# A change to a kernel

A Trainium2 kernel in Tile. Each change is traced through the code before it is run; then its result is given, and at the end why.

## The inputs

From the reference program:

~~~python
D_MODEL = 1024
BATCH = 1
SEQ = 512
DEPTH = 1
N_META = 16
GRID_W = 64
NA_WIN_ROWS = 8
NA_WIN_COLS = 16
NA_HEADS = 8
NA_HEAD_DIM = 64
NA_WIDTH = NA_HEADS * NA_HEAD_DIM
GLA_HEADS = 4
GLA_DK = 64
GLA_DV = 128
GLA_KW = GLA_HEADS * GLA_DK
GLA_VW = GLA_HEADS * GLA_DV
GLA_GATE_RANK = 16
GLA_GATE_TAU = 16.0
GLA_CHUNK = 64
MIX_WIDTH = NA_WIDTH + GLA_VW
IN_COLS = 3 * NA_WIDTH + 2 * GLA_KW + 2 * GLA_VW + 2 * GLA_GATE_RANK
D_FF = 2816
CONV_W = 3
RMS_EPS = 1e-6
HEAD_DIM = 64
ATTN_Q_HEADS = D_MODEL // (2 * HEAD_DIM)
ATTN_KV_HEADS = ATTN_Q_HEADS // 4
ATTN_GROUP = ATTN_Q_HEADS // ATTN_KV_HEADS
ATTN_WIDTH = ATTN_Q_HEADS * HEAD_DIM
KV_WIDTH = ATTN_KV_HEADS * HEAD_DIM
WINDOW = 128
BLOCK = 128
ROPE_THETA = 500000.0
ROT_DIM = HEAD_DIM // 4
RWKV_HEADS = D_MODEL // (2 * HEAD_DIM)
RWKV_WIDTH = RWKV_HEADS * HEAD_DIM
DECAY_RANK = 64
ICLR_RANK = 64
GATE_RANK = 128
N_BRANCH = 2
D_FF_2 = 4 * D_MODEL
PLE_DIM = 256
NORM_EPS = 1e-6
GN_EPS = 64e-5
O_Q = 0
def setup_inputs(seed=0):
    out = dict(first_inputs(seed))
    for name, value in second_inputs(seed + 1).items():
        if name != "x":
            out[name + "_2"] = value
    return out
def setup_inputs(seed=0):
    import zlib
    import numpy as np
    out = dict(_drawn_inputs(seed))
    spreads = {}
    factors = {'ffn_conv_b': 3.225,
     'norm_mix_2': 3.439,
     'q_norm_2': 8.0,
     'k_norm_2': 8.0,
     'sink_2': 8.0,
     'w2_2': 6.412,
     'k_k_2': 38.4,
     'k_a_2': 4.629,
     'lnx_w_2': 43.816,
     'lnx_b_2': 64.0,
     'norm_ple_2': 200.0,
     'norm_ffn_2': 8.0,
     'p_2': 6.623,
     'w_ple_gate_2': 8.0,
     'w_ple_2': 6.61}
    for name, (base, spread) in spreads.items():
        noise = np.random.default_rng([zlib.crc32(name.encode()), seed]).standard_normal(out[name].shape)
        drawn = base * np.exp(spread * noise) if base else spread * noise
        out[name] = __import__('jax').numpy.asarray(drawn.astype(out[name].dtype))
    for name, factor in factors.items():
        out[name] = (out[name] * factor).astype(out[name].dtype)
    return out
~~~

## The kernel

This version passes the check below. Parts that the changes do not touch are left out, as marked.

~~~python
from contextlib import ExitStack
import numpy as np
import concourse.bass as bass
import concourse.tile as tile
from concourse import mybir
F32 = mybir.dt.float32
F32R = mybir.dt.float32r
AF = mybir.ActivationFunctionType
ALU = mybir.AluOpType
AX = mybir.AxisListType
PSUM = bass.MemoryType.PSUM
DRAM = bass.MemoryType.DRAM
D = 1024
S = 512
NM = 16
T = NM + S
DFF = 2816
OFF = 12
TF = T - OFF
# ... lines 20 to 28 left out
        for ks, kc in kchunks:
# ... lines 30 to 63 left out
_SRC = {"w_qkv_2": "w_in_2"}
def _pack_w(w, groups, kchunks, rows=None):
    if rows is not None:
        w = w[rows]
    parts = []
    for cols in groups:
        wc = w[:, cols]
        for ks, kc in kchunks:
            b = wc[128 * ks:128 * (ks + kc)].reshape(kc, 128, len(cols))
            parts.append(np.ascontiguousarray(b.transpose(1, 0, 2)).ravel())
    return np.concatenate(parts)
# ... lines 75 to 81 stand in the diff
    _VOFF[_n] = _o
    _o += _c
NV = _o
def _consts():
    f = np.float32
    i = np.arange(128)
    same = (i[:, None] // 64) == (i[None, :] // 64)
    le = (i[:, None] <= i[None, :])
    ge = (i[:, None] >= i[None, :])
    c = {}
    c["ident"] = np.eye(128, dtype=f)
# ... lines 93 to 96 left out
    na = np.zeros((3, 128, 272), f)
# ... lines 98 to 100 left out
    for t, (q0, w0) in enumerate(((0, 0), (16, 8), (48, 32))):
        cq, ck = q0 + ci[:, None], w0 + j[None, :]
        cs = np.clip(cq - 8, 0, 48)
        na[t, :, :256] = np.where((ck >= cs) & (ck < cs + 16), 0.0, BIG)
    c["namask"] = na.transpose(1, 0, 2).reshape(128, 816)
    i6 = np.arange(64)
    for n, rv in (("rmask_f", False), ("rmask_b", True)):
        tok = 63 - i6 if rv else i6
        before = (lambda s_, t_: s_[:, None] > t_[None, :]) if rv else (lambda s_, t_: s_[:, None] < t_[None, :])
# ... lines 110 to 123 left out
_COFF, _NC = {}, [0, 0]
# ... lines 125 to 129 left out
class Ker:
    def __init__(self, tc, ins, dump=None):
        self.tc, self.nc, self.ins = tc, tc.nc, ins
        self.es = ExitStack()
        self.dump = dump or (lambda *a: None)
    def pool(self, name, bufs=1, space=None, es=None):
        kw = {} if space is None else {"space": space}
        return (es or self.es).enter_context(self.tc.tile_pool(name=name, bufs=bufs, **kw))
    def setup(self):
# ... lines 139 to 146 left out
        self.eps = self.cp.tile([128, 1], F32, name="eps")
# ... lines 148 to 152 left out
        self.ident = self.c("ident")
# ... lines 154 to 156 left out
    def v(self, n, i=0):
        o = _VOFF[n] + i
        return self.vec[:, o:o + 1]
# ... lines 160 to 164 left out
    def split(self, hi, lo, src, gain=None, eng=None):
        nc = self.nc
        if gain is None:
            a = nc.scalar.activation(hi, src, AF.Copy)
            v = (eng or nc.vector).tensor_tensor(lo, src, hi, ALU.subtract)
            return [a, v]
        else:
            nc.scalar.activation(hi, src, AF.Copy, scale=gain)
            nc.vector.scalar_tensor_tensor(lo, src, gain, hi, ALU.mult, ALU.subtract)
# ... lines 174 to 180 left out
    def gemm(self, name, hi, lo, splits, cb, pp, rng=None, krng=None, nb=2, each=False, tag="g", late=0):
# ... lines 182 to 196 left out
        for gi in (rng if rng is not None else range(len(plan))):
# ... lines 198 to 202 left out
            if each:
                ps = [pp.tile([128, 512], F32, tag="g", name=f"ps_{name}_{gi}_{s0}") for s0, s1 in splits]
            else:
                pw = pp.tile([128, len(splits), 512], F32, tag=tag, name=f"ps_{name}_{gi}", bufs=nb)
                ps = [pw[:, si] for si in range(len(splits))]
            for off, ks, kc in chunks:
                wh, wl = self.wload(name, off, kc, ncol)
                for k in range(kc):
                    kk = ks + k - k0
                    for pi, (a, b) in enumerate(((wh, hi), (wh, lo), (wl, hi))):
                        bk = b[kk // 4][:, kk % 4] if isinstance(b, tuple) else b[:, kk]
                        for si, (s0, s1) in enumerate(splits):
                            mm = nc.tensor.matmul(
                                ps[si][:ncol, :s1 - s0], a[:, k, :], bk[:, s0:s1],
                                start=(ks == k0 and k == 0 and pi == 0),
                                stop=(ks + k == kend - 1 and pi == 2))
            self.marks.append(self.last + [mm])
            cb(gi, ps if each else pw)
    def part(self, name, gi, ci, ps, hi, lo, s0, s1, first):
        nc = self.nc
        ncol, chunks = _PLANS[name][0][gi]
        off, ks, kc = chunks[ci]
        wh, wl = self.wload(name, off, kc, ncol)
        for k in range(kc):
            kk = ks + k
            for n, (a, b) in enumerate(((wh, hi), (wh, lo), (wl, hi))):
                nc.tensor.matmul(ps[:ncol, :s1 - s0], a[:, k, :], b[kk // 4][:, kk % 4, s0:s1],
                                 start=first and k == 0 and n == 0, stop=not first and k == kc - 1 and n == 2)
    def gemm_outer(self, name, hi, lo, splits, cb, pp, rng):
        nc = self.nc
        plan = _PLANS[name][0]
        for gi in rng:
            ncol, chunks = plan[gi]
            ws = [self.wload(name, off, kc, ncol) + [ks] for off, ks, kc in chunks]
            kn = sum(c[2] for c in chunks)
            for si, (s0, s1) in enumerate(splits):
                ps = pp.tile([128, 512], F32, tag="g", name=f"ps_{name}_{gi}_{si}")
                n = 0
                for wh, wl, ks in ws:
                    for k in range(wh.shape[1]):
                        kk = ks + k
                        for a, b in ((wh, hi), (wh, lo), (wl, hi)):
                            bk = b[kk // 4][:, kk % 4] if isinstance(b, tuple) else b[:, kk]
# ... lines 246 to 252 stand in the diff
            r = pool.tile([128, n], F32, tag="rs_r", name=name + "_r", bufs=1)
        nb = -(-n // 128)
        while n % nb or (n > 512 and nb % 2):
            nb += 1
        bs = n // nb
        ps = pp.tile([128, 512], F32, tag="s", name=f"{name}_ps")
        for i in range(nb):
            for j, a in enumerate(accs):
# ... lines 261 to 267 stand in the diff
            ps = pp.tile([128, 512], F32, tag="s", name=f"{name}_pr{a}")
            for i in range(step):
                nc.tensor.matmul(ps[:, bs * i:bs * i + bs], rc[:, a + i:a + i + 1].to_broadcast([bs, 128]), self.ident[:bs, :bs],
                                 start=True, stop=True)
            nc.scalar.activation(r[:, bs * a:bs * (a + step)], ps[:, :bs * step], AF.Copy)
        return r
    def block1(self, emit):
        nc, tc, ins = self.nc, self.tc, self.ins
        ap, cp = self.ap, self.cp
        ident = self.ident
        es0 = ExitStack()
# ... lines 279 to 281 left out
        pn_ = self.pool("pn", 3, PSUM, esp)
        ps_ = self.pool("ps", 2, PSUM, esp)
# ... lines 284 to 286 left out
        x0T = ins["x0T"]
        u_hi, u_lo = self.act8("u")
        acc = [n0.tile([128, T], F32, name=f"acc0{i}") for i in range(2)]
        rs = nrm.tile([128, T], F32, tag="rs_r", name="rs0")
        rsq = nrm.tile([128, T], F32, tag="rs_acc", name="rsq")
        splits = [(0, 272), (272, 528)]
        def load_x(k):
            xk = n0.tile([128, T], F32, tag="xk", name=f"xk{k}", bufs=3)
            nc.sync.dma_start(xk, x0T[:, k, :])
            self.split(u_hi[k // 4][:, k % 4, :], u_lo[k // 4][:, k % 4, :], xk, self.v("norm_mix_pre", k))
            if k == 0:
                return xk
            if k < 2:
                nc.scalar.activation(acc[k], xk, AF.Square)
            else:
                sq = n0.tile([128, T], F32, tag="rs_sq", name=f"sq0_{k}", bufs=2)
                nc.scalar.activation(sq, xk, AF.Square)
                (nc.gpsimd, nc.vector)[k % 2].tensor_tensor(acc[k % 2], acc[k % 2], sq, ALU.add)
        first = (0, 1, 3)
        pf = [[pl.tile([128, 512], F32, tag=tg, name=f"ps_first{g}_{i}") for i, (pl, tg) in enumerate(((pg, "g"), (pn_, "n")))] for g in first]
        for h in range(2):
# ... lines 308 to 315 left out
            for k in range(4 * h, 4 * h + 4):
                if k > 0:
                    load_x(k)
                for (ncol, wh, wl), pp in zip(ws, pf):
                    for n, (a, b) in enumerate(((wh, u_hi), (wh, u_lo), (wl, u_hi))):
                        for (s0, s1), p in zip(splits, pp):
                            nc.tensor.matmul(p[:ncol, :s1 - s0], a[:, k % 4, :], b[h][:, k % 4, s0:s1], start=(k == 0 and n == 0), stop=(k == 7 and n == 2))
            if h == 0:
                nc.sync.dma_start(self.cst[0], ins["cst"])
        self.cst.append(nrm.tile([128, _NC[1]], F32, name="cst1"))
        nc.sync.dma_start(self.cst[1], ins["cst1"])
        self.rstd_fin(acc, T, None, ps_, "rs0", rs)
        nc.scalar.activation(rsq, rs, AF.Copy, scale=-0.125)
# ... lines 329 to 331 left out
        na = self.pool("na", 2, None, es2)
        ON = na.tile([128, 4, 512], F32, name="ON", bufs=1)
        es1 = ExitStack()
        gl = self.pool("gla", 1, None, es1)
        zT = gl.tile([33, T], F32, name="zT")
        nc.gpsimd.memset(zT[32:33, :], 1.0)
        up = gl.tile([33, 512], F32, name="up")
        nc.sync.dma_start(up, ins["gla_up"])
        qg, kg = {}, {}
        Vg = gl.tile([128, 4, 512], F32, name="Vg")
        Vgm = gl.tile([16, 512], F32, name="Vgm")
        sg = gl.tile([128, 4, T], F32, name="sg")
        ggh = gl.tile([128, 1], F32, name="ggh")
        nc.vector.tensor_scalar(ggh, self.v("gla_out_gain"), 0.5, None, ALU.mult)
        cur = {}
        def cb_gla(gi, si, ps):
            s0, s1 = splits[si]
            n = s1 - s0
            gi, j = (gi + 1) // 2, (gi + 1) % 2
            f = 2 * (gi - 3) + j if gi < 5 else 2 * (gi - 5) + j
            if gi == 0:
                nc.vector.tensor_tensor(zT[:32, s0:s1], ps[:32, :n], rs[:32, s0:s1], ALU.mult)
            elif gi == 1:
                if si == 0:
                    qg[j] = gl.tile([128, T], F32, tag="qg", name=f"qg{j}")
                nc.vector.scalar_tensor_tensor(qg[j][:, s0:s1], ps[:, :n], 0.125, rs[:, s0:s1], ALU.mult, ALU.mult)
            elif gi == 2:
                if si == 0:
                    kg[j] = gl.tile([128, T], F32, tag="kg", name=f"kg{j}")
# ... lines 361 to 367 stand in the diff
                    pt = pg.tile([128, 4, 128], F32, tag="g", name=f"pvt{f}")
                    for i in range(4):
                        nc.tensor.transpose(pt[:, i, :], vT[:, 16 + 128 * i:144 + 128 * i], ident)
                    nc.scalar.activation(Vg[:, :, 128 * f:128 * f + 128], pt, AF.Copy)
                    pm = pg.tile([128, 512], F32, tag="g", name=f"pvm{f}")
                    nc.tensor.transpose(pm[:16, :128], vT[:, 0:16], ident)
# ... lines 374 to 380 stand in the diff
                nc.vector.scalar_tensor_tensor(sg[:, f, s0:s1], sg[:, f, s0:s1], 1.0, gT[:, s0:s1], ALU.add, ALU.mult)
        tri = [self.c("tri_f"), self.c("tri_b")]
        gm = self.c("gmask").rearrange("p (d t) -> p d t", d=2)
        TT = [(128, 16 + 128 * i) for i in range(4)] + [(16, 0)]
        upv = up.rearrange("p (d h) -> p d h", d=2)
        def gla(p):
            las = []
            for i, (m, o) in enumerate(TT):
                px = ps_.tile([128, 512], F32, tag="s", name=f"pla{p}{i}")
                pxv = px[:m, :256].rearrange("p (d h) -> p d h", d=2)
                nc.tensor.matmul(pxv, zT[:, o:o + m], upv[:, :, 128 * p:128 * p + 128], start=True, stop=True)
                la = gl.tile([128, 256], F32, tag="SS", name=f"la{p}{i}", bufs=9)
                t1 = gl.tile([128, 256], F32, tag="KEt", name=f"lat{p}{i}", bufs=5)
                nc.scalar.activation(t1[:m], px[:m, :256], AF.Abs)
                nc.vector.tensor_scalar(la[:m], px[:m, :256], 0.0, None, ALU.min)
                las.append((la, t1))
            for (la, t1), (m, o) in zip(las, TT):
                last = nc.scalar.activation(t1[:m], t1[:m], AF.Exp, scale=-1.0)
            with tc.issue_after(last.ins):
                for (la, t1), (m, o) in zip(las, TT):
                    nc.scalar.activation(t1[:m], t1[:m], AF.Ln, bias=1.0)
            for (la, t1), (m, o) in zip(las, TT):
                nc.vector.tensor_tensor(la[:m], la[:m], t1[:m], ALU.subtract)
            las = [x[0] for x in las]
            QS = [gl.tile([128, T], F32, tag=f"QS{h}", name=f"QS{p}{h}") for h in range(2)]
            KI = [gl.tile([128, T], F32, tag=f"KI{h}", name=f"KI{p}{h}") for h in range(2)]
            KE = [gl.tile([128, T], F32, tag=f"KE{h}", name=f"KE{p}{h}") for h in range(2)]
            DEC = gl.tile([128, 2, 9], F32, tag="DEC", name=f"DEC{p}")
            for d in range(2):
                pb = ps_.tile([128, 512], F32, tag="s", name=f"pb{p}{d}")
                pbm = ps_.tile([128, 512], F32, tag="s", name=f"pbm{p}{d}")
                cs = slice(128 * d, 128 * d + 128)
# ... lines 413 to 420 stand in the diff
                nc.scalar.activation(iE[:, :16], pbm[:, :16], AF.Exp, scale=-1.0 / 16)
# ... lines 422 to 431 stand in the diff
            KEt = []
            for i, (m, o) in enumerate(TT):
                pt = ps_.tile([128, 2, 128], F32, tag="s", name=f"pke{p}{i}")
                for d in range(2):
                    nc.tensor.transpose(pt[:m, d, :], KE[d][:, o:o + m], ident)
                t = gl.tile([128, 2, 128], F32, tag="KEt", name=f"KEt{p}{i}", bufs=5)
                nc.scalar.activation(t[:m], pt[:m], AF.Copy)
                KEt.append(t)
            SS = [gl.tile([128, 2, 128], F32, tag="SS", name=f"SS{p}{c}", bufs=9) for c in range(9)]
            nc.gpsimd.memset(SS[0][:, 0, :], 0.0)
            nc.gpsimd.memset(SS[8][:, 1, :], 0.0)
            hh = [slice(64 * e, 64 * e + 64) for e in range(2)]
            vcs = [slice(256 * p + 128 * e, 256 * p + 128 * e + 128) for e in range(2)]
            for i in range(8):
                for d, c in ((0, i), (1, 8 - i)):
                    if d == 0 or i == 0:
                        pd = ps_.tile([128, 2, 128], F32, tag="s", name=f"pds{p}{i}{d}")
# ... lines 449 to 456 left out
                    nc.vector.scalar_tensor_tensor(SS[cn][:, d, :], SS[c][:, d, :], DEC[:, d, c:c + 1], pd[:, d, :], ALU.mult, ALU.add)
            ssq = gl.tile([128, 5, 2], F32, tag="gss", name=f"gss{p}")
            nc.gpsimd.memset(ssq, 1.0)
            ons = []
            for i, (m, o) in enumerate(TT):
                on = gl.tile([128, 2, 128], F32, tag="KEt", name=f"gon{p}{i}", bufs=5)
                for e in range(2):
                    am = gl.tile([128, 2, 128], F32, tag="am", name=f"am{p}{i}{e}", bufs=2)
                    at = gl.tile([128, 128], F32, tag="at", name=f"at{p}{i}{e}", bufs=4)
                    pa = ps_.tile([128, 2, 128], F32, tag="s", name=f"pa{p}{i}{e}")
                    for d in range(2):
                        nc.tensor.matmul(pa[:m, d, :m], KI[d][hh[e], o:o + m], QS[d][hh[e], o:o + m], start=True, stop=True)
                    nc.vector.tensor_tensor(am[:m, :, :m], pa[:m, :, :m], gm[:m, :, :m], ALU.mult)
                    nc.vector.tensor_tensor(at[:m, :m], am[:m, 0, :m], am[:m, 1, :m], ALU.add)
                    po = ps_.tile([128, 128], F32, tag="s", name=f"po{p}{i}{e}")
                    V = Vg[:, i, vcs[e]] if i < 4 else Vgm[:, vcs[e]]
                    nc.tensor.matmul(po[:m], at[:m, :m], V, start=True, stop=False)
                    for cc in range(2 if i < 4 else 1):
                        r, c = (hh[cc], 1 + 2 * i + cc) if i < 4 else (slice(0, 16), 0)
                        n = min(m, 64)
                        for d in range(2):
                            nc.tensor.matmul(po[r], QS[d][hh[e], o + n * cc:o + n * cc + n], SS[c][hh[e], d, :], start=False, stop=d == 1)
                    nc.scalar.activation(on[:m, e, :], po[:m], AF.Square, accum_out=ssq[:m, i, e:e + 1])
                    nc.vector.tensor_copy(on[:m, e, :], po[:m])
                ons.append(on)
            nc.scalar.activation(ssq, ssq, AF.Sqrt, bias=self.eps, scale=1.0 / 128)
            nc.vector.reciprocal(ssq, ssq)
            cur["on"] = ons, ssq
        def gla_out(p):
            HP = slice(2 * p, 2 * p + 2)
            ons, ssq = cur["on"]
            for i, (m, o) in enumerate(TT):
                on = ons[i]
                nc.vector.tensor_tensor(on[:m], on[:m], ssq[:m, i].rearrange("p (h o) -> p h o", o=1).to_broadcast([m, 2, 128]), ALU.mult)
                pt = ps_.tile([128, 2, 128], F32, tag="s", name=f"pot{p}{i}")
                for e in range(2):
                    nc.tensor.transpose(pt[:, e, :m], on[:m, e, :], ident[:m, :m])
                y = gl.tile([128, 2, 128], F32, tag="gy", name=f"gy{p}{i}", bufs=1)
                nc.vector.scalar_tensor_tensor(y[:, :, :m], pt[:, :, :m], ggh, sg[:, HP, o:o + m], ALU.mult, ALU.mult)
                self.split(mixg[0][:, HP, o:o + m], mixg[1][:, HP, o:o + m], y[:, :, :m])
# ... lines 497 to 533 stand in the diff
                        pt = pg.tile([128, 4, 128], F32, tag="g", name=f"pvw{p}{hf}")
                        for i in range(4):
                            ct, b = 2 * hf + i // 2, i % 2
# ... lines 537 to 586 stand in the diff
            tc.cur_priority -= n * 1000000
        gemm = lambda cb, *g: self.gemm_outer("w_in", u_hi, u_lo, splits, cb, pg, g)
        triple = lambda p: range(13 + 3 * p, 16 + 3 * p)
        qg[0] = gl.tile([128, T], F32, tag="qg", name="qg0")
        kg[0] = gl.tile([128, T], F32, tag="kg", name="kg0")
        dst = (zT[:32], qg[0], kg[0])
        for i, (s0, s1) in enumerate(splits):
            for t, p in zip(dst, pf):
                o, x = t[:, s0:s1], p[i][:t.shape[0], :s1 - s0]
                (nc.vector.tensor_copy(o, x) if i else nc.scalar.activation(o, x, AF.Copy))
        nc.vector.tensor_tensor(zT[:32], zT[:32], rs[:32], ALU.mult)
        nc.vector.scalar_tensor_tensor(qg[0], qg[0], 0.125, rs, ALU.mult, ALU.mult)
        nc.vector.tensor_tensor(kg[0], kg[0], rs, ALU.mult)
# ... lines 600 to 615 left out
        pl = self.pool("ple", 1, None, es2)
        pp = pl.tile([128, 2, S], F32, name="pp")
        nc.sync.dma_start(pp, ins["pT"])
        p_hi, p_lo = [pl.tile([128, 2, S], F32R, name="p" + x) for x in ("_hi", "_lo")]
        self.split(p_hi, p_lo, pp)
        def cb_p(k, ps):
            t = pl.tile([128, S], F32, tag="pe", name=f"ple{k}", bufs=2)
            nc.scalar.activation(t, ps[0], AF.Copy)
            nc.sync.dma_start(self.pled[k], t)
        tc.cur_priority += 3000000
        self.gemm("w_ple_2", p_hi, p_lo, [(0, S)], cb_p, pg, each=True)
# ... lines 627 to 634 stand in the diff
            psm = ps_.tile([128, 4, 16], F32, tag="s", name=f"psm{e}")
            rr = slice(64 * e, 64 * e + 64)
            for p in range(4):
                nc.tensor.matmul(psm[:16, p, :], QM[rr, p, :], KM[rr, p, :], start=True, stop=True)
            nc.scalar.activation(pmq.rearrange("q (p e) k -> q p e k", e=2)[:, :, e, :], psm[:16], AF.Copy)
        mm_ = na2.tile([16, 8, 1], F32, name="mm_")
        msum = na2.tile([16, 8, 1], F32, name="msum")
        nc.vector.tensor_reduce(mm_, pmq, AX.X, ALU.min)
        nc.vector.tensor_tensor(pmq, pmq, mm_.to_broadcast([16, 8, 16]), ALU.subtract)
        nc.scalar.activation(pmq, pmq, AF.Exp, scale=-1.0)
        nc.vector.tensor_reduce(msum, pmq, AX.X, ALU.add)
        nc.vector.reciprocal(msum, msum)
# ... lines 647 to 679 stand in the diff
            self.dump("mixg_" + nn, mixg[i])
        esp.close()
        pg = self.pool("pgf", 6, PSUM, es0)
        ps_ = self.pool("psf", 2, PSUM, es0)
        fp = self.pool("ffn", 2, None, es0)
        nr2 = self.pool("nr2", 1, None, es0)
        h1 = fp.tile([128, 8, TF], F32, name="h1", bufs=1)
        mx = fp.tile([128, 8, TF], F32, name="mixs", bufs=1)
        HT = TF // 2
        sp1 = [(OFF, OFF + HT), (OFF + HT, T)]
        sp2 = [(0, HT), (HT, TF)]
# ... lines 691 to 694 left out
        fa, fb = self.act4("fa"), [fp.tile([128, 4, T], F32R, name="fb" + x, bufs=1) for x in ("_hi", "_lo")]
        f_hi, f_lo = zip(fa, fb)
        f_hi, f_lo = [tuple(t[:, :, :TF] for t in x) for x in (f_hi, f_lo)]
        def sumsq(acc, x, first, name, late):
            n = x.shape[-1]
            if first:
                nc.scalar.activation(acc, x, AF.Square)
            else:
                sq = nr2.tile([128, T], F32, tag="rs_sq", name="sq_" + name, bufs=2)
                nc.scalar.activation(sq[:, :n], x, AF.Square)
                eng = nc.vector if late else nc.gpsimd
                eng.tensor_tensor(acc, acc, sq[:, :n], ALU.add)
        def mix_half(a):
            s0, s1 = sp2[a]
            def cb(k, ps):
                nc.scalar.activation(mx[:, k, s0:s1], ps[0][:, :HT], AF.Copy)
                sumsq(acc1[:, s0:s1], mx[:, k, s0:s1], k == 0, f"m{k}{a}", True)
            self.gemm("w_o", (mixn[0], mixg[0]), (mixn[1], mixg[1]), [sp1[a]], cb, pg, each=True, late=0 if a else 6)
        def post_half(a):
            s0, s1 = sp2[a]
            self.rstd_fin(acc1[:, s0:s1], HT, nrm, ps_, f"rs1{a}", r1[:, s0:s1])
            for k in range(8):
                xk = nr2.tile([128, T], F32, tag="xk", name=f"xk2_{k}{a}", bufs=2)[:, :HT]
                nc.sync.dma_start(xk, x0T[:, k, OFF + s0:OFF + s1])
                nc.gpsimd.tensor_tensor(mx[:, k, s0:s1], mx[:, k, s0:s1], r1[:, s0:s1], ALU.mult)
                nc.vector.scalar_tensor_tensor(h1[:, k, s0:s1], mx[:, k, s0:s1], self.v("norm_mix_post", k), xk, ALU.mult, ALU.add)
# ... lines 721 to 732 left out
        st = {}
# ... lines 734 to 736 left out
        def cb_ffn(gi, ps, halves=sp2):
# ... lines 738 to 764 left out
        H = S // 2
# ... lines 766 to 786 left out
    def block2_pre(self):
# ... lines 788 to 793 left out
        self.rs = self.cp.tile([128, S], F32, name="rsh")
# ... lines 795 to 815 left out
    def front(self, pg, ps_):
        nc = self.nc
        H = S // 2
# ... lines 819 to 842 left out
    def block2(self, out):
        nc, tc, ins = self.nc, self.tc, self.ins
        ident, v, c = self.ident, self.v, self.c
        es0 = ExitStack()
        pg = self.pool("pg2", 2, PSUM, es0)
        ps_ = self.pool("ps2", 2, PSUM, es0)
# ... lines 849 to 855 left out
        rs = self.rs
# ... lines 857 to 863 left out
        WA = rk.tile([128, S], F32, name="WA")
        GL = self.hacc
# ... lines 866 to 876 left out
        both = ((nc.scalar.activation, (AF.Copy,)), (nc.vector.tensor_copy, ()))
        ev = lambda e, o, i: both[e][0](o, i, *both[e][1])
        H = [slice(64 * e, 64 * e + 64) for e in range(2)]
# ... lines 880 to 882 left out
        R, Kt, V, gate = {}, {}, {}, {}
# ... lines 884 to 891 left out
        def shift(gi, z, eng=nc.vector):
            if gi < 2:
                mi, dst = 12 + gi, (WA, GL)[gi]
            else:
                p, j = (gi - 2) // 3, (gi - 2) % 3
                mi = (4 + p, p, 8 + p)[j]
                dct, nm, bf = ((Kt, "zk", 1), (R, "zr", 1), (V, "zv", 2))[j]
                dst = dct[p] = rk.tile([128, S], F32, tag=nm, name=f"{nm}{p}", bufs=bf)
# ... lines 900 to 915 left out
        def prep(p):
            st = {}
# ... lines 918 to 935 left out
            sq = tmp(f"ksq{p}")
# ... lines 937 to 943 left out
            nb = tmp(f"knb{p}")
# ... lines 945 to 952 left out
            for d in range(2):
# ... lines 954 to 967 left out
                iE = rk.tile([128, S], F32, tag="iEr", name=f"iEr{p}{d}", bufs=1)
# ... lines 969 to 988 left out
                for hf in ((0, 1), (1, 0))[d]:
# ... lines 990 to 993 left out
                    for e in range(2):
                        rr = slice(64 * e, 64 * e + 64)
                        pp = ps_.tile([128, 4, 128], F32, tag="s", name=f"pP{p}{d}{hf}{e}")
# ... lines 997 to 1001 left out
                for e in range(2):
                    for b in range(2):
                        r0 = 64 * (1 - e) + 32 * b
# ... lines 1005 to 1031 left out
        def finish(p, st, u, PCs, XH, LF, M, pool=pa_, tag="a"):
# ... lines 1033 to 1039 left out
            for e in range(2):
                for b in range(2):
                    r0 = 64 * (1 - e) + 32 * b
                    nc.sync.dma_start(M[e][r0:r0 + 32, :, :, 32 * b:32 * b + 32].rearrange("p d c t -> p (d c) t"), sv[e, :, b].rearrange("u s t -> s u t"))
            AXt = LF[:, 0:16, :].rearrange("p (d c) t -> p d c t", d=2)
            R = [slice(64 * (1 - e), 64 * (1 - e) + 32) for e in range(2)]
            Q = [slice(64 * (1 - e) + 32, 64 * (1 - e) + 64) for e in range(2)]
# ... lines 1047 to 1064 left out
        def chain(p, st, u, PCs, XH, LF, M):
# ... lines 1066 to 1085 left out
            for s in range(8):
# ... lines 1087 to 1093 left out
                if s > 0:
# ... lines 1095 to 1097 left out
                    w0, w = w, rk.tile([128, 2, 64], F32, tag="w", name=f"w{p}{s}", bufs=2)
# ... lines 1099 to 1128 left out
                    Sn = rk.tile([128, 2, 64], F32, tag="S", name=f"S{p}{s}", bufs=2)
# ... lines 1130 to 1141 left out
            sq = yt.rearrange("p (c v) -> p c v", c=8)
# ... lines 1143 to 1149 left out
            for e in range(2):
                rr = slice(64 * e, 64 * e + 64)
                for a in range(2):
                    nc.vector.tensor_tensor(YT[64 * a:64 * a + 64, :, rr], Yp[rr, a], sp[rr, a].to_broadcast([64, 4, 64]), ALU.mult)
            pt = pc_.tile([128, 4, 128], F32, tag="y", name=f"pyt{p}")
# ... lines 1155 to 1165 left out
        QT = self.ap.tile([128, 4, 512], F32, tag="act4", name="QT", bufs=6)
        KV = self.ap.tile([128, 2112], F32, tag="act4", name="KV", bufs=6)
        KVv = KV[:, :1024].rearrange("p (i c) -> p i c", i=4)
        def qkv():
            for gi, (ncol, chunks) in enumerate(_PLANS["w_qkv_2"][0]):
# ... lines 1171 to 1179 left out
                for i in range(4):
                    if gi < 2:
                        ov = QT[:, i, :].rearrange("p (j g d) -> p g j d", j=4, g=2)[:, gi]
# ... lines 1183 to 1187 left out
        def qknorm():
            cosv = c("cos").rearrange("p (i o d) -> p i o d", i=4, o=1)
            sinv = c("sin").rearrange("p (i o d) -> p i o d", i=4, o=1)
            for i in range(4):
                for nm, X, H, go in (("q", QT[:, i].rearrange("p (h d) -> p h d", h=8), 8, 0),
                                     ("k", KVv[:, i, 0:128].rearrange("p (h d) -> p h d", h=2), 2, 64)):
                    jk = tmp(f"jk{nm}{i}", "ft")
                    jv = jk[:, :64 * H].rearrange("p (h d) -> p h d", h=H)
                    nc.scalar.activation(jv, X, AF.Square)
                    ss = b2.tile([128, H, 1], F32, tag="ss" + nm, name=f"ss{nm}{i}", bufs=2)
# ... lines 1198 to 1211 left out
        def attention(fp):
# ... lines 1213 to 1234 left out
            pTs = [m2[:, 384 * i:384 + 384 * i] for i in range(4)]
            n_ = 0
            for n in range(4):
# ... lines 1238 to 1240 left out
                nm = b2.tile([128, 8], F32, tag="nm", name=f"nm{n}", bufs=2)
                sm = b2.tile([128, 8], F32, tag="asm", name=f"asm{n}", bufs=2)
                for j in range(4):
                    pSs = []
                    for g in range(2):
                        rr = slice(64 * g, 64 * g + 64)
# ... lines 1247 to 1250 left out
                    for g, pS in enumerate(pSs):
                        h, col = 4 * g + j, 2 * j + g
                        s, pT = sn[n_ % 5][:, :128 * nk], pTs[n_ % 4][:, :128 * nk]
# ... lines 1254 to 1260 left out
                        po = pS[:, 384:448]
# ... lines 1262 to 1296 left out
        st = prep(0)
# ... lines 1298 to 1300 left out
        st = prep(1)
# ... lines 1302 to 1304 left out
        st = prep(2)
# ... lines 1306 to 1308 left out
        st = prep(3)
# ... lines 1310 to 1342 left out
        acc = fp.tile([128, S], F32, tag="rs_acc", name="acc4", bufs=1)
# ... lines 1344 to 1351 left out
        def half(hf):
# ... lines 1353 to 1394 left out
        st = {}
# ... lines 1396 to 1400 left out
    def sqacc(self, acc, x, first, pool, name, n=TF):
# ... lines 1402 to 1404 left out
        else:
            sq = pool.tile([128, T], F32, tag="rs_sq", name="sq_" + name, bufs=2)
# ... lines 1407 to 1442 left out
def build(nc, arrays, out):
    ins = {k: nc.dram_tensor(f"in_{k}", a.shape, F32, kind="ExternalInput").ap() for k, a in arrays.items()}
# ... lines 1445 to 1461 left out
~~~

## The check

Each version is built for the chip and then run in the instruction-level simulator with its race detector on. The run must end, and the outputs must be finite and agree with the reference within bounds. A version can fail by a data race, a semaphore race, a deadlock, NaN or inf, wrong values, a read of memory that it has not written, or a refusal by the build. The simulator fills memory that was never written with NaN and refuses most reads of bytes that still belong to an earlier tile. Tile gives a tile its slot at its first write; tiles of one tag take their slots in the order in which the code first writes them, while other ready work may be reordered; a deadlock over slots is found when the kernel is built. The race detector takes semaphore waits and drains, with what follows from them, as order. Queue order serves between TensorE's matmuls and transposes, except in the row-tile case below; on another engine it does not order a compute instruction's write after an earlier compute instruction's read, whatever the distance. It also counts as data races, when nothing orders them, two engines on one PSUM bank and 32-partition quadrant, reads included; two matmuls from different row tiles of one tiling mode into one bank and quadrant; and two Pool instructions in which different Q7 cores both read or both write the same 16 partitions, the cores being counted from each operand's start partition. A wait on an engine's compute instruction covers its earlier compute instructions. Most reads of SBUF or PSUM bytes last written under another tensor's name are refused, padding included.

## Change 1, to the kernel above

~~~diff
--- before.py
+++ after.py
@@ -75,7 +75,7 @@
 _VEC = [("norm_mix_pre", 8), ("gla_out_gain", 1), ("norm_mix_post", 8), ("norm_ffn_pre", 8),
         ("ffn_conv_w", 132), ("ffn_conv_b", 44), ("norm_ffn_post", 8), ("norm_mix_2", 8), ("shift_mu_2", 14),
         ("a0_2", 8), ("k_k_2", 4), ("k_a_2", 4), ("r_k_2", 8), ("lnx_w_2", 4), ("lnx_b_2", 4),
-        ("norm_ffn_2", 8), ("norm_ple_2", 8)]
+        ("norm_ffn_2", 8), ("norm_ple_2", 8), ("na_out_gain", 4)]
 _VOFF = {}
 _o = 0
 for _n, _c in _VEC:
@@ -246,7 +246,7 @@
                             nc.tensor.matmul(ps[:ncol, :s1 - s0], a[:, k, :], bk[:, s0:s1], start=(n == 0), stop=(n == 3 * kn - 1))
                             n += 1
                 cb(gi, si, ps)
-    def rstd_fin(self, acc, n, pool, pp, name, r=None, rc=None):
+    def rstd_fin(self, acc, n, pool, pp, name, r=None, rc=None, scale=1.0):
         nc = self.nc
         accs = acc if isinstance(acc, list) else [acc]
         if r is None:
@@ -261,7 +261,7 @@
                 nc.tensor.matmul(ps[:bs, i:i + 1], a[:, bs * i:bs * i + bs], self.onesd[:, 0:1], start=j == 0, stop=j == len(accs) - 1)
         if rc is None:
             rc = self.cp.tile([128, 8], F32, tag="rc", name=name + "_rc", bufs=1)[:bs, :nb]
-        nc.scalar.activation(rc, ps[:bs, :nb], AF.Sqrt, bias=self.eps[:bs])
+        nc.scalar.activation(rc, ps[:bs, :nb], AF.Sqrt, bias=self.eps[:bs], scale=scale)
         nc.vector.reciprocal(rc, rc)
         step = nb if n <= 512 else nb // 2
         for a in range(0, nb, step):
@@ -361,7 +361,7 @@
                 nc.vector.tensor_tensor(kg[j][:, s0:s1], ps[:, :n], rs[:, s0:s1], ALU.mult)
             elif gi in (3, 4):
                 if si == 0:
-                    cur["v"] = gl.tile([128, T], F32, tag="vT", name=f"vT{f}", bufs=2)
+                    cur["v"] = na.tile([128, 640], F32, tag="st", name=f"vT{f}", bufs=2)
                 vT = cur["v"]
                 nc.vector.tensor_tensor(vT[:, s0:s1], ps[:, :n], rs[:, s0:s1], ALU.mult)
                 if si == 1:
@@ -374,7 +374,7 @@
                     nc.scalar.activation(Vgm[:, 128 * f:128 * f + 128], pm[:16, :128], AF.Copy)
             else:
                 if si == 0:
-                    cur["v"] = gl.tile([128, T], F32, tag="vT", name=f"gT{f}", bufs=2)
+                    cur["v"] = na.tile([128, 640], F32, tag="st", name=f"gT{f}", bufs=2)
                 gT = cur["v"]
                 nc.vector.tensor_tensor(gT[:, s0:s1], ps[:, :n], rs[:, s0:s1], ALU.mult)
                 nc.scalar.activation(sg[:, f, s0:s1], gT[:, s0:s1], AF.Tanh, scale=0.5)
@@ -413,8 +413,7 @@
                 for i in range(4):
                     nc.tensor.matmul(pb[:, 128 * i:128 * i + 128], las[i][:, cs], tri[d], start=True, stop=True)
                 nc.tensor.matmul(pbm[:, :16], las[4][:16, cs], tri[d][:16, :16], start=True, stop=True)
-                E = gl.tile([128, T], F32, tag="E", name=f"E{p}{d}")
-                iE = gl.tile([128, T], F32, tag="iE", name=f"iE{p}{d}")
+                E, iE = QS[d], KI[d]
                 nc.scalar.activation(E[:, 16:], pb, AF.Exp, scale=1.0 / 16)
                 nc.scalar.activation(E[:, :16], pbm[:, :16], AF.Exp, scale=1.0 / 16)
                 nc.scalar.activation(iE[:, 16:], pb, AF.Exp, scale=-1.0 / 16)
@@ -422,10 +421,10 @@
                 Ex = E[:, 16:].rearrange("p (c t) -> p c t", t=64)
                 last = 63 if d == 0 else 0
                 mlast = 15 if d == 0 else 0
-                nc.vector.tensor_tensor(QS[d], qg[p], E, ALU.mult)
-                nc.vector.tensor_tensor(KI[d], kg[p], iE, ALU.mult)
                 nc.scalar.activation(DEC[:, d, 1:9], Ex[:, :, last], AF.Copy)
                 nc.scalar.activation(DEC[:, d, 0:1], E[:, mlast:mlast + 1], AF.Copy)
+                nc.vector.tensor_tensor(KI[d], kg[p], iE, ALU.mult)
+                nc.vector.tensor_tensor(QS[d], qg[p], E, ALU.mult)
                 kx, ki = [t[d][:, 16:].rearrange("p (c t) -> p c t", t=64) for t in (KE, KI)]
                 nc.vector.tensor_tensor(kx, ki, DEC[:, d, 1:9].rearrange("p (c o) -> p c o", o=1).to_broadcast([128, 8, 64]), ALU.mult)
                 nc.vector.tensor_tensor(KE[d][:, :16], KI[d][:, :16], DEC[:, d, 0:1].to_broadcast([128, 16]), ALU.mult)
@@ -497,37 +496,58 @@
         nm = self.c("namask").rearrange("p (t k) -> p t k", t=3)
         QM = na.tile([128, 4, 16], F32, name="QM", bufs=1)
         KM = na.tile([128, 4, 16], F32, name="KM", bufs=1)
-        VM = [na.tile([16, 128], F32, name=f"VM{p}", bufs=1) for p in range(4)]
-        def window(dst, ps, si, tagm):
-            iv_ = ps[:, 16:272] if si == 0 else ps[:, 0:256]
-            rv_ = rs[:, 16 + 256 * si:272 + 256 * si]
-            for ct, w0 in enumerate((0, 8, 24, 32)):
-                iv, rv = [t.rearrange("p (r c) -> p r c", c=64)[:, :, w0:w0 + 32] for t in (iv_, rv_)]
-                ov = dst[:, ct, 128 * si:128 * si + 128].rearrange("p (r c) -> p r c", c=32)
-                nc.vector.tensor_tensor(ov, iv, rv, ALU.mult)
-            if si == 0:
-                nc.vector.tensor_tensor(tagm, ps[:, 0:16], rs[:, :16], ALU.mult)
-                nc.gpsimd.tensor_copy(dst[:, :, 256:272], tagm.rearrange("p (o k) -> p o k", o=1).to_broadcast([128, 4, 16]))
+        VMz = [na.tile([128, 128], F32, name=f"VMz{p}", bufs=1) for p in range(4)]
+        ptm = na.tile([128, 512], F32, name="PTM", bufs=1)
+        for t in VMz + [ptm]:
+            nc.gpsimd.memset(t, 0.0)
+        own = [slice(0, 64), slice(64, 128)]
+        def stage(dst, ps, si, r):
+            nc.vector.tensor_tensor(dst[:, 256 * si:256 * si + 256], ps[:, 16:272] if si == 0 else ps[:, 0:256], r[:, 16 + 256 * si:272 + 256 * si], ALU.mult)
         def cb_na(gi, si, ps):
             p, j = (gi - 13) // 3, (gi - 13) % 3
+            if si == 0:
+                cur["st"] = na.tile([128, 640], F32, tag="st", name=f"st{p}{j}")
+            st = cur["st"]
             if j == 0:
+                stage(st, ps, si, rsq)
                 if si == 0:
-                    cur["Q"] = na.tile([128, 4, 128], F32, tag="QW", name=f"QW{p}")
                     nc.vector.tensor_tensor(QM[:, p, :], ps[:, 0:16], rsq[:, :16], ALU.mult)
-                iv = (ps[:, 16:272] if si == 0 else ps[:, 0:256]).rearrange("p (r t c) -> p r t c", r=4, t=4)
-                rv = rsq[:, 16 + 256 * si:272 + 256 * si].rearrange("p (r t c) -> p r t c", r=4, t=4)
-                base = cur["Q"][:, 0, 127 - 64 * si:128 - 64 * si]
-                ov = bass.AP(base.tensor, base.offset, [list(base.ap[0]), [-16, 4], [128, 4], [-1, 16]])
-                nc.vector.tensor_tensor(ov, iv, rv, ALU.mult)
+                else:
+                    def tiles(e):
+                        b = st[own[e], 463:464]
+                        return bass.AP(b.tensor, b.offset, [list(b.ap[0]), [16, 4], [-64, 8], [-1, 16]])
+                    cur["QS"] = qs = na.tile([128, 2, 4, 128], F32R, tag="QS", name=f"QS{p}", bufs=1)
+                    qv = qs.rearrange("p e t (r c) -> p e t r c", c=16)
+                    for e in range(2):
+                        nc.scalar.activation(qv[own[e], e], tiles(e), AF.Copy)
+                    for e in range(2):
+                        nc.vector.tensor_tensor(qv[own[1 - e], e], tiles(e), qv[own[e], e], ALU.subtract)
             elif j == 1:
+                stage(st[:, 64:576], ps, si, rs)
+                K = st.rearrange("p (r c) -> p r c", c=64)
                 if si == 0:
-                    cur["K"] = na.tile([128, 4, 272], F32, tag="KW", name=f"KW{p}")
-                window(cur["K"], ps, si, KM[:, p, :])
+                    nc.vector.tensor_tensor(KM[:, p, :], ps[:, 0:16], rs[:, :16], ALU.mult)
+                    km = KM[:, p:p + 1, :].to_broadcast([128, 2, 16])
+                    nc.gpsimd.memset(K[:, 0:1, :], 0.0)
+                    nc.gpsimd.memset(K[:, 9:10, :], 0.0)
+                    nc.gpsimd.tensor_copy(K[:, 0, :].rearrange("p (a b) -> p a b", a=2)[:, :, 16:32], km)
+                    nc.gpsimd.tensor_copy(K[:, 9, 8:40].rearrange("p (a b) -> p a b", a=2), km)
+                else:
+                    cur["KS"] = ks = na.tile([128, 2, 2, 640], F32R, tag="KS", name=f"KS{p}", bufs=1)
+                    for e in range(2):
+                        nc.scalar.activation(ks[own[e], e, 0], st[own[e]], AF.Copy)
+                        nc.vector.tensor_copy(ks[own[1 - e], e, 0], st[own[e]])
+                    for e in range(2):
+                        nc.gpsimd.tensor_tensor(ks[own[e], e, 1], st[own[e]], ks[own[e], e, 0], ALU.subtract)
+                        nc.vector.tensor_tensor(ks[own[1 - e], e, 1], st[own[e]], ks[own[e], e, 0], ALU.subtract)
             else:
                 if si == 0:
-                    cur["V"] = na.tile([128, 4, 272], F32, tag="VTW", name=f"VTW{p}", bufs=1)
-                    cur["vm"] = na.tile([128, 16], F32, tag="vtm", name=f"vtm{p}")
-                window(cur["V"], ps, si, cur["vm"])
+                    cur["V"] = na.tile([128, 4, 256], F32, tag="VTW", name=f"VTW{p}", bufs=1)
+                    nc.vector.tensor_tensor(st[:, 512:528], ps[:, 0:16], rs[:, :16], ALU.mult)
+                iv_, rv_ = ps[:, 16:272] if si == 0 else ps[:, 0:256], rs[:, 16 + 256 * si:272 + 256 * si]
+                for ct, w0 in enumerate((0, 8, 24, 32)):
+                    iv, rv = [t.rearrange("p (r c) -> p r c", c=64)[:, :, w0:w0 + 32] for t in (iv_, rv_)]
+                    nc.vector.tensor_tensor(cur["V"][:, ct, 128 * si:128 * si + 128].rearrange("p (r c) -> p r c", c=32), iv, rv, ALU.mult)
                 if si == 1:
                     VW = na.tile([128, 8, 128], F32, tag="VW", name=f"VW{p}")
                     for hf in range(2):
@@ -537,50 +557,58 @@
                             nc.tensor.transpose(pt[:, i, :], cur["V"][:, ct, 128 * b:128 * b + 128], ident)
                         nc.scalar.activation(VW[:, 4 * hf:4 * hf + 4, :], pt, AF.Copy)
                     pm = pg.tile([128, 512], F32, tag="g", name=f"pvwm{p}")
-                    nc.tensor.transpose(pm[:16, :128], cur["vm"], ident)
-                    nc.scalar.activation(VM[p], pm[:16, :128], AF.Copy)
-                    cur[p] = (cur["Q"], cur["K"], VW)
+                    nc.tensor.transpose(pm[:16, :128], st[:, 512:528], ident)
+                    for e in range(2):
+                        nc.scalar.activation(VMz[p][64 * e:64 * e + 16, own[e]], pm[:16, own[e]], AF.Copy)
+                    cur[p] = (cur["QS"], cur["KS"], VW)
         def na_pair(p):
-            QW, KW, VW = cur[p]
+            QS, KS, VW = cur[p]
             sm = na.tile([128, 2, 4], F32, tag="sm", name=f"sm{p}")
             bms = [[], []]
             for t, s in enumerate((15, 7, -1)):
                 for e in range(2):
                     h = 2 * p + e
-                    rt = na.tile([128, 256], F32, tag="rpb", name=f"rpb{h}{t}", bufs=2)
+                    rt = na.tile([128, 256], F32, tag="rpb", name=f"rpb{h}{t}", bufs=1)
                     tb = ins["rpb"][h:h + 1, :]
                     src = bass.AP(tb.tensor, tb.offset + 16 + s - 15, [[32, 8], [1, 16], [1, 256]])
                     nc.sync.dma_start(rt, src)
                     bm = na.tile([128, 272], F32, tag="bm", name=f"bm{h}{t}", bufs=4)
-                    nc.gpsimd.tensor_tensor(bm[:, :256], nm[:, t, :256], rt, ALU.subtract)
-                    nc.gpsimd.memset(bm[:, 256:], 0.0)
+                    g0, m0 = (0, 256) if t == 1 else (16, 0)
+                    nc.gpsimd.tensor_tensor(bm[:, g0:g0 + 256], nm[:, t, :256], rt, ALU.subtract)
+                    nc.gpsimd.memset(bm[:, m0:m0 + 16], 0.0)
                     bms[e].append(bm)
             for ct in range(4):
-                pzs = []
+                r0, g0, m0 = (1, 0, 256) if ct in (1, 2) else (0, 16, 0)
+                w0 = (0, 8, 24, 32)[ct]
+                if ct % 2 == 0:
+                    PT = na.tile([128, 2, 2, 256], F32, tag="pT", name=f"pT{p}{ct}", bufs=1)
                 for e in range(2):
-                    rr = slice(64 * e, 64 * e + 64)
                     pz = pn_.tile([128, 512], F32, tag="n", name=f"pS{p}{ct}{e}")
-                    nc.tensor.matmul(pz[:, :272], QW[rr, ct, :], KW[rr, ct, :], start=True, stop=True)
-                    pzs.append(pz)
-                for e, pz in enumerate(pzs):
+                    for x in range(2):
+                        kv = KS[:, e, x, :].rearrange("p (r c) -> p r c", c=64)[:, r0:r0 + 9, w0:w0 + 32]
+                        nc.tensor.matmul(pz[:, :288].rearrange("p (r c) -> p r c", c=32), QS[:, e, ct, :], kv, start=x == 0, stop=x == 1)
                     s = na.tile([128, 272], F32, tag="s", name=f"s{p}{ct}{e}", bufs=3)
                     mx = na.tile([128, 1], F32, tag="mx", name=f"mx{p}{ct}{e}", bufs=4)
-                    nc.vector.tensor_tensor_reduce(s, pz[:, :272], bms[e][(0, 1, 1, 2)[ct]], 1.0, 1e38, ALU.add, ALU.min, mx)
+                    nc.vector.tensor_tensor_reduce(s, pz[:, g0:g0 + 272], bms[e][(0, 1, 1, 2)[ct]], 1.0, 1e38, ALU.add, ALU.min, mx)
                     nc.scalar.activation(s, s, AF.Exp, bias=mx, scale=-1.0, accum_out=sm[:, e, ct:ct + 1])
                     nc.vector.reciprocal(sm[:, e, ct:ct + 1], sm[:, e, ct:ct + 1])
-                    nc.tensor.transpose(pz[:, 0:128], s[:, 0:128], ident)
-                    nc.tensor.transpose(pz[:, 128:256], s[:, 128:256], ident)
-                    nc.tensor.transpose(pz[:16, 272:400], s[:, 256:272], ident)
-                    pT = na.tile([128, 256], F32, tag="pT", name=f"pTs{p}{ct}{e}", bufs=2)
-                    pTm = na.tile([16, 128], F32, tag="pTm", name=f"pTm{p}{ct}{e}", bufs=2)
-                    nc.vector.tensor_copy(pT, pz[:, :256])
-                    nc.scalar.activation(pTm, pz[:16, 272:400], AF.Copy)
-                    po = pz[:, 400:464]
+                    nc.vector.tensor_scalar(s, s, sm[:, e, ct:ct + 1], None, ALU.mult)
                     for b in range(2):
-                        nc.tensor.matmul(po, pT[:, 128 * b:128 * b + 128], VW[:, 2 * ct + b, 64 * e:64 * e + 64],
-                                         start=(b == 0), stop=False)
-                    nc.tensor.matmul(po, pTm, VM[p][:, 64 * e:64 * e + 64], start=False, stop=True)
-                    nc.scalar.activation(ON[:, ct, 128 * p + 64 * e:128 * p + 64 * e + 64], po, AF.Copy, scale=sm[:, e, ct:ct + 1])
+                        nc.tensor.transpose(pz[:, 128 * b:128 * b + 128], s[:, g0 + 128 * b:g0 + 128 * b + 128], ident)
+                    nc.tensor.transpose(pz[:16, 288:416], s[:, m0:m0 + 16], ident)
+                    nc.vector.tensor_copy(PT[:, e, ct % 2, :], pz[:, :256])
+                    nc.scalar.activation(ptm[64 * e:64 * e + 16, 128 * ct:128 * ct + 128], pz[:16, 288:416], AF.Copy)
+                if ct % 2 == 0:
+                    continue
+                po = pn_.tile([128, 512], F32, tag="n", name=f"po_na{p}{ct}")
+                half = slice(128 * ct - 128, 128 * ct + 128)
+                nc.tensor.matmul(po[:, :256], VMz[p], ptm[:, half], start=True, stop=False)
+                for c in range(2):
+                    for b in range(2):
+                        for e in range(2):
+                            nc.tensor.matmul(po[own[e], 128 * c:128 * c + 128], VW[:, 2 * (ct - 1 + c) + b, own[e]], PT[:, e, c, 128 * b:128 * b + 128],
+                                             start=False, stop=c == 1 and b == 1)
+                nc.scalar.activation(ON[:, p, half], po[:, :256], AF.Copy)
         def low(n, fn, *args):
             tc.cur_priority += n * 1000000
             fn(*args)
@@ -627,8 +655,8 @@
         tc.cur_priority -= 3000000
         mixn = self.act4("mixn")
         na2 = self.pool("na2", 1, None, es2)
-        gr = na2.tile([128, 512], F32, name="na_gain")
-        nc.sync.dma_start(gr, ins["na_gain"].to_broadcast([128, 512]))
+        gr = na2.tile([16, 512], F32, name="na_gain")
+        nc.sync.dma_start(gr, ins["na_gain"].to_broadcast([16, 512]))
         ONm = na2.tile([16, 512], F32, name="ONm")
         pmq = na2.tile([16, 8, 16], F32, name="pmq")
         for e in range(2):
@@ -647,33 +675,40 @@
         ptm = ps_.tile([128, 8, 16], F32, tag="s", name="ptm")
         for h in range(8):
             nc.tensor.transpose(ptm[:16, h, :], pmq[:, h, :], ident[:16, :16])
-        ptms = na2.tile([16, 8, 16], F32, name="ptms")
-        nc.vector.tensor_copy(ptms, ptm[:16])
-        pom = ps_.tile([128, 8, 64], F32, tag="s", name="pom")
-        for h in range(8):
-            nc.tensor.matmul(pom[:16, h, :], ptms[:, h, :], VM[h // 2][:, 64 * (h % 2):64 * (h % 2) + 64], start=True, stop=True)
-        nc.vector.tensor_tensor(ONm.rearrange("p (h d) -> p h d", h=8), pom[:16], msum.to_broadcast([16, 8, 64]), ALU.mult)
-        ss = na2.tile([128, 5], F32, name="nss")
-        nc.vector.memset(ss, 1.0)
-        srcs = [(128, ON[:, ct, :]) for ct in range(4)] + [(16, ONm)]
-        for ct, (m, src) in enumerate(srcs):
-            jk = na2.tile([128, 512], F32, tag="nj", name=f"nj{ct}")
-            nc.scalar.activation(jk[:m], src, AF.Square, accum_out=ss[:m, ct:ct + 1])
-        nc.scalar.activation(ss, ss, AF.Sqrt, bias=self.eps, scale=1.0 / 512)
+        ptms = na2.tile([128, 8, 16], F32, name="ptms")
+        for e in range(2):
+            nc.vector.tensor_copy(ptms[64 * e:64 * e + 16, e:8:2], ptm[:16, e:8:2])
+        for e in range(2):
+            pom = ps_.tile([128, 4, 64], F32, tag="s", name=f"pom{e}")
+            for p in range(4):
+                nc.tensor.matmul(pom[:16, p, :], ptms[64 * e:64 * e + 16, 2 * p + e, :], VMz[p][64 * e:64 * e + 16, own[e]], start=True, stop=True)
+            nc.vector.tensor_tensor(ONm.rearrange("q (p e d) -> q p e d", e=2, d=64)[:, :, e], pom[:16], msum[:, e:8:2].to_broadcast([16, 4, 64]), ALU.mult)
+        rn = na2.tile([128, 512], F32, name="nrs")
+        nacc = na2.tile([128, 512], F32, name="nacc")
+        for p in range(4):
+            sq = na2.tile([128, 512], F32, tag="no2", name=f"nsq{p}", bufs=2) if p else nacc
+            nc.scalar.activation(sq, ON[:, p, :], AF.Square)
+            if p:
+                nc.vector.tensor_tensor(nacc, nacc, sq, ALU.add)
+        self.rstd_fin(nacc, 512, None, ps_, "rsn", rn, scale=2.0)
+        def grid(t):
+            b = t[:, 127:128]
+            return bass.AP(b.tensor, b.offset, [list(b.ap[0]), [-16, 8], [128, 4], [-1, 16]])
+        for p in range(4):
+            o2 = na2.tile([128, 512], F32, tag="no2", name=f"no2{p}", bufs=2)
+            nc.vector.scalar_tensor_tensor(o2, ON[:, p, :], self.v("na_out_gain", p), rn, ALU.mult, ALU.mult)
+            hv, lv = [t[:, p, 16:].rearrange("p (r t c) -> p r t c", r=8, t=4) for t in mixn]
+            self.split(hv, lv, grid(o2))
+        ss = na2.tile([16, 1], F32, name="nss")
+        jk = na2.tile([16, 512], F32, name="nj")
+        nc.scalar.activation(jk, ONm, AF.Square, accum_out=ss)
+        nc.scalar.activation(ss, ss, AF.Sqrt, bias=self.eps[:16], scale=1.0 / 512)
         nc.vector.reciprocal(ss, ss)
-        for ct, (m, src) in enumerate(srcs):
-            o2 = na2.tile([128, 512], F32, tag="no2", name=f"no2{ct}", bufs=2)
-            nc.vector.scalar_tensor_tensor(o2[:m], src, ss[:m, ct:ct + 1], gr[:m], ALU.mult, ALU.mult)
-            pt = ps_.tile([128, 4, 128], F32, tag="s", name=f"pnt{ct}")
-            for f in range(4):
-                nc.tensor.transpose(pt[:, f, :m], o2[:m, 128 * f:128 * f + 128], ident[:m, :m])
-            if ct < 4:
-                base = pt[:, 0, 127:128]
-                iv = bass.AP(base.tensor, base.offset, [list(base.ap[0]), [128, 4], [-16, 8], [-1, 16]])
-                hv, lv = [t[:, :, 16:].rearrange("p f (r c) -> p f r c", c=64)[:, :, :, 16 * ct:16 * ct + 16] for t in mixn]
-            else:
-                iv, hv, lv = pt[:, :, :16], mixn[0][:, :, :16], mixn[1][:, :, :16]
-            self.split(hv, lv, iv)
+        nc.vector.scalar_tensor_tensor(jk, ONm, ss, gr, ALU.mult, ALU.mult)
+        pt = ps_.tile([128, 4, 128], F32, tag="s", name="pnt")
+        for f in range(4):
+            nc.tensor.transpose(pt[:, f, :16], jk[:, 128 * f:128 * f + 128], ident[:16, :16])
+        self.split(mixn[0][:, :, :16], mixn[1][:, :, :16], pt[:, :, :16])
         es2.close()
         for i, nn in ((0, "hi"), (1, "lo")):
             self.dump("mixn_" + nn, mixn[i])
~~~

### Trace

1. The hunks, in order.
- `_VEC`: adds four columns `na_out_gain`; `NV` grows.
- `rstd_fin`: a `scale` argument on the Sqrt.
- `cb_gla`: `vT`, `gT` move to pool `na`, tag `st`, [128,640], bufs 2.
- `gla`: `E, iE` alias `QS[d], KI[d]`; the `DEC` copies move ahead of the in-place products.
- NA setup: `VMz[p]` [128,128] and `ptm` [128,512], zeroed on GpSimd.
- `cb_na`: staging tile `st`; new float32r tiles `QS` [128,2,4,128] and `KS` [128,2,2,640]; `V` narrows to 256; `VMz` filled from `pm`.
- `na_pair`: two score matmuls into `pz[:, :288]`; `PT` tile; new `po` in tag `n`; `ON` now indexed by `p`.
- Tail: `gr` on 16 partitions, `ptms` on 128, `pom` per `e`, `rstd_fin` with `scale=2.0`, `grid` access pattern.

2. In-place `E`, `iE`. The four Exp lines write `QS[d]` and `KI[d]` whole (16 + 512 columns). `DEC` reads `E[:, 16:]` and `E[:, mlast]`, and both copies now stand before `tensor_tensor(QS[d], qg[p], E, ...)`. Tile tracks that write after the reads, so `DEC` sees the decay and not the product. The products overlap their input exactly.

3. Tag `st`, two slots. Each `vT`, `gT` and `st` is consumed inside its own callback pair (si = 0, 1); the last reader for j = 2 is `transpose(pm[:16, :128], st[:, 512:528], ident)`. Nothing in `na_pair` reads `st`, so no slot waits on later code. Reads: j = 0 touches 463 + 48 = 511 at most and 463 − 448 − 15 = 0 at least, all staged. For j = 1, `st[own[e]]` reads 640 columns: 64..575 staged, rows 0 and 9 (0..63, 576..639) memset.

4. Query order. Old tile t, element (r, c) landed at 127 − 16r − c. New: element (t, r', c') reads 463 + 16t − 64r' − c' = 64(7 − r') + 16t + (15 − c'), stored at 16r' + c'. With r = 7 − r', c = 15 − c' that is 127 − 16r − c. The order is unchanged.

5. Hi/lo stacking. `qv[own[e], e]` holds hi; `qv[own[1-e], e]` holds lo. `ks[:, e, 0]` holds K hi on both halves, `ks[:, e, 1]` K lo on both. Contraction over 128 partitions gives (Qhi + Qlo)·Khi, then (Qhi + Qlo)·Klo with `start=x == 0`. The sum is Q·K.

6. Key windows. ct = 0: r0 = 0, w0 = 0; row 0 columns 16:32 carry the meta keys, so `pz[:, 16:288]` is 16 meta then 256 grid; `bm` for t = 0 has g0 = 16, m0 = 0. ct = 3: w0 = 32, row 0 columns 48:64 also carry them (`a=2`, `16:32`). ct = 1: rows 1..9, w0 = 8, row 9 columns 8:24 land at `pz[:, 256:272]`. ct = 2: w0 = 24, columns 24:40, the second copy. All match `g0, m0`. 288 fp32 fit one bank.

7. Are the two-input instructions legal? `tensor_tensor(qv[own[1-e], e], tiles(e), qv[own[e], e])` has both inputs on `own[e]`; only the output moves. Both `ks` subtractions have both inputs on `own[e]` too. The Trainium skill, page "VectorE: DVE Perf Modes", has the back end compare the start partitions of the SBUF inputs; they agree at 0 or 64. In the tail, `pom` is PSUM and `msum` starts at partition 0. The float32r outputs come from ScalarE, VectorE and GpSimd tensor instructions, not from a DMA cast.

8. GpSimd neighbours. Does a pair meet the rule on different Q7 cores? The memsets and copies on `K` start at partition 0 with 128 partitions, so core k keeps partitions 16k... The subtraction for e = 0 has all operands at partition 0, 64 partitions. For e = 1 all start at 64; counted from the start partition, cores 0..3 cover partitions 64..127, where a full-height instruction uses cores 4..7. So the e = 1 subtraction reads and writes partitions 64..127 with other cores than any 128-partition Pool instruction.

9. Which Pool instructions can be unordered with it? On the same bytes, it reads `st[64:128]`, which the memsets and copies wrote; Tile tracks that read after write and waits. It also depends on the ScalarE copy of `ks[own[1], 1, 0]`, which itself waits for those Pool writes. Its neighbour e = 0 uses partitions 0..63, disjoint. On other tiles, `nc.gpsimd.tensor_tensor(bm[:, g0:g0 + 256], nm[:, t, :256], rt, ...)` and the `bm` memsets read and write all 128 partitions and have no data edge to `ks`. The check words its rule by partitions, not by bytes; read that way, this pair is a race unless Tile orders it. The Trainium skill's page "GPSIMD Engine Reference" states the hazard only for data one core wrote and another reads. On shared bytes the pair is ordered; on separate tiles no data is shared. The suspicion closes for shared data and stays a risk otherwise.

10. `po` accumulation. `matmul(po[:, :256], VMz[p], ptm[:, half], start=True)` writes all 128 partitions, columns 0..255, setting the bits. The eight later matmuls have `start=False` and add on `own[e]`. All contract over 128 partitions, so there is one row tile. `VMz[p]` is block-shaped: rows 64e..64e+15, columns `own[e]`; the other rows of `VMz` and `ptm` are zero from the memsets. For ct = 1, `half` = 0:256, written at ct = 0, 1; for ct = 3, 256:512. `VW` index 2(ct − 1 + c) + b runs 0..3, then 4..7.

11. Tag `n`, three banks. `pz` is released after the two copies out; `po` reads only `PT`, `ptm`, `VMz[p]` and `VW`, written earlier. `PT` (bufs 1) for ct = 2 waits for the ct = 1 matmuls, which need nothing later. The VectorE read of `pz[:, :256]` and the ScalarE read of `pz[:16, 288:416]` share a bank inside one tile, which Tile serializes.

12. `pom`. Row tiles 0 and 64 each get their own PSUM tile; with two `s` slots, a reused bank waits for the earlier tile's reader. `ptms[64e:64e+16, 2p+e]` is exactly what `e:8:2` wrote. The Python name `ptm` is rebound here; the calls of `na_pair` are in omitted lines, and `ON` is consumed only after this point.

13. Norm. `nacc` sums four squares; the matmul with `onesd` sums partitions, 512 features in all. The other calls norm 1024 features with scale 1, so `onesd` acts as 1/1024 and `scale=2.0` gives 1/512; its setup is left out. n = 512 gives nb = 4, bs = 128. `grid`: (r, t, c) reads 127 − 16r + 128t − c, range 0..511, matching step 4. The packing of `na_out_gain` into the vector input is left out.

14. Space, per partition. Added: `st` 5120, `QS` 4096, `KS` 10240, `VMz` unchanged, `ptm` 2048, `PT` +2048, `nrs` and `nacc` 4096. Removed: `vT`, `E`, `iE` at least 8448, `QW` 4096, `KW` 8704, `rpb` 1024, `pTm` 1024. The listed items, which lie in different pools, sum to about +4 KiB; the total cannot be formed.

15. Weighing. No certain fault shows in indices, written bytes, PSUM bits or slots. The riskiest new access is the e = 1 GpSimd subtraction at partition 64; its reads are closed by `nc.scalar.activation(ks[own[e], e, 0], st[own[e]], AF.Copy)`, on which it depends. A Pool race report is the first remaining risk, then space and float32r operand checks at build. The forecast is a pass.

Verdict before the run: it passes the check (chance of passing: 57 in 100).

### Result

The version passed the check. It also gave the right result on a Trainium2 chip.

## Why change 1 passed

A near version failed with a data race:

~~~text
PsumBankConflict: PSUM bank conflict (core 0): PE WRITE(pom_3683) and the earlier PE WRITE(pom_3683) both use PSUM bank 7, partitions 0-31, and nothing orders them: the earlier instruction is PE instruction #1673 and engine PE is only synchronized with PE instructions through #1667. PSUM collision: two Tensor Engine matmuls from different row tiles (stationary operands at SBUF partitions 0 and 64, tiling mode 32x32) write the same PSUM bank quadrant (partitions 0-15 and 0-15) without ordering. The PE array runs different row tiles of one tiling mode concurrently; on trn2 this is NRT error 1004 (PSUM_COLLISION) at 4 or more fp32 columns per matmul and silently wrong sums at 1-2 columns.
[cut]
~~~

From that version to this one:

~~~diff
--- before.py
+++ after.py
@@ -679,8 +679,9 @@
         for e in range(2):
             nc.vector.tensor_copy(ptms[64 * e:64 * e + 16, e:8:2], ptm[:16, e:8:2])
-        pom = ps_.tile([128, 8, 64], F32, tag="s", name="pom")
-        for h in range(8):
-            nc.tensor.matmul(pom[:16, h, :], ptms[64 * (h % 2):64 * (h % 2) + 16, h, :], VMz[h // 2][64 * (h % 2):64 * (h % 2) + 16, own[h % 2]], start=True, stop=True)
-        nc.vector.tensor_tensor(ONm.rearrange("p (h d) -> p h d", h=8), pom[:16], msum.to_broadcast([16, 8, 64]), ALU.mult)
+        for e in range(2):
+            pom = ps_.tile([128, 4, 64], F32, tag="s", name=f"pom{e}")
+            for p in range(4):
+                nc.tensor.matmul(pom[:16, p, :], ptms[64 * e:64 * e + 16, 2 * p + e, :], VMz[p][64 * e:64 * e + 16, own[e]], start=True, stop=True)
+            nc.vector.tensor_tensor(ONm.rearrange("q (p e d) -> q p e d", e=2, d=64)[:, :, e], pom[:16], msum[:, e:8:2].to_broadcast([16, 4, 64]), ALU.mult)
         rn = na2.tile([128, 512], F32, name="nrs")
         nacc = na2.tile([128, 512], F32, name="nacc")
~~~

The weakest place is the meta-token product in the tail. The change fills `VMz[p][64 * e:64 * e + 16, own[e]]`, so the values for `e = 1` start at partition 64. The stationary operand must follow them, as `ptms[64 * e:64 * e + 16, 2 * p + e, :]`. The matmuls then come from two row tiles, 0 and 64, and both write `pom[:16]`. Before the change both operands started at partition 0, one row tile, so queue order protected the single `pom`.

The near version kept one `pom` of [128, 8, 64] fp32, 2048 bytes, one bank, alternating row tiles with `h % 2`. The message names that case: two PE writes to `pom_3683`, bank 7, partitions 0-31, stationary operands at 0 and 64. At 64 columns per matmul it gives error 1004 on trn2.

The rule is in the message and in the Trainium skill, page "PSUM — Partial Sum Buffer": different row tiles of one tiling mode may not write one bank and quadrant at once, and software must keep them apart. The line `pom = ps_.tile([128, 4, 64], F32, tag="s", name=f"pom{e}")` inside `for e in range(2)` gives each row tile its own tile. Two live tiles sit in different banks, and a reused slot waits for the earlier tile's reader.

The trace in hindsight. Step 12 decided it: each row tile has its own `pom{e}`. Step 15 ranked the GpSimd subtraction riskiest; the near run failed at `pom`. The sum in step 14 is right, though its pools are not all open at once: `VM` and `VMz` both take 4 × 512 = 2048 bytes per partition, and its items net 27648 − 23296 = 4352 bytes. It omits the removal of `vtm` (128) and the narrowing of `VTW` (256), which leaves 3968, still about +4 KiB; `nj` is 2048 before and after. Step 9 left the doubt open for separate tiles, and rightly: "no data is shared" does not clear it, since two cores on the same 16 partitions is a real hazard. The detector reported no such pair; what ordered them is not shown. Steps 12 and 13 rested on left-out lines: `na_pair` calls, `onesd`, `na_out_gain` packing. The result settles these, space and the float32r operands.

To carry over. When a change moves a small matmul's operands to another start partition such as 64, list every matmul that writes the same PSUM tile. Check that those from different row tiles of one tiling mode do not share a bank and quadrant without a wait or an explicit drain.
